# A change to a kernel

A Trainium2 kernel in raw Bass. Each change is traced through the code before it is run; then its result is given, and at the end why.

## The inputs

From the reference program:

~~~python
D_MODEL = 1024
BATCH = 1
SEQ = 512
DEPTH = 2
HEAD_DIM = 64
N_HEADS = D_MODEL // HEAD_DIM
A_KV_HEADS = 4
CMP_BLOCK = 32
CMP_STRIDE = 16
CMP_HIDDEN = 256
SEL_BLOCK = 64
N_SELECT = 16
WINDOW_A = 512
QUERY_BLOCK = 128
B_KV_HEADS = 2
WINDOW_B = 128
N_A_LAYERS = max(1, DEPTH // 2)
D_FF = 2816
CONV_WIDTH = 3
ROPE_THETA = 10000.0
EPS = 1e-6
NEG = -1e30
FORCE = 1e6
A_SPLIT = [N_HEADS * HEAD_DIM] + [A_KV_HEADS * HEAD_DIM] * 6 + [3 * N_HEADS]
A_IN_COLS = sum(A_SPLIT)
N_EVEN = (DEPTH + 1) // 2
N_ODD = DEPTH // 2
BLOCK = 128
A_HEADS = 8
A_KV_HEADS_2 = 2
A_GROUP = A_HEADS // A_KV_HEADS_2
A_HEAD_DIM = D_MODEL // 16
A_WINDOW = 128
A_WIDTH = A_HEADS * A_HEAD_DIM
A_KV_WIDTH = A_KV_HEADS_2 * A_HEAD_DIM
B_WIDTH = D_MODEL // 2
POOL_WINDOWS = (2, 4, 8, 16)
B_GROUPS = len(POOL_WINDOWS)
B_GROUP_DIM = B_WIDTH // B_GROUPS
EVEN_IN = A_WIDTH + 2 * A_KV_WIDTH + B_WIDTH
C_HEADS = 8
C_NOPE = 64
C_ROPE = 32
C_VDIM = 64
C_Q_RANK = D_MODEL // 4
D_BLOCKS = 8
def setup_inputs(seed=0):
    out = dict(first_inputs(seed))
    for name, value in second_inputs(seed + 1).items():
        if name != "x":
            out[name + "_2"] = value
    return out
def setup_inputs(seed=0):
    import zlib
    import numpy as np
    out = dict(_drawn_inputs(seed))
    spreads = {}
    factors = {'norm_attn': 5.98,
     'kv_norm': 8.0,
     'b_sinks': 13.401,
     'e_norm_mix_2': 4.47,
     'e_sink_2': 8.0,
     'e_pool_scale_2': 4.854,
     'o_norm_mix_2': 10.96,
     'o_g_cq_2': 42.315,
     'o_g_ckv_2': 47.186,
     'o_conv_b_2': 23.68,
     'o_lru_ba_2': 200.0,
     'o_lru_bx_2': 64.0,
     'final_norm_2': 23.195,
     'norm_mlp_2': 7.159}
    for name, (base, spread) in spreads.items():
        noise = np.random.default_rng([zlib.crc32(name.encode()), seed]).standard_normal(out[name].shape)
        drawn = base * np.exp(spread * noise) if base else spread * noise
        out[name] = jnp.asarray(drawn.astype(out[name].dtype))
    for name, factor in factors.items():
        out[name] = (out[name] * factor).astype(out[name].dtype)
    return out
~~~

## The kernel

This version passes the check below. Parts that the changes do not touch are left out, as marked.

~~~python
from contextlib import ExitStack
import numpy as np
import concourse.bass as bass
from concourse import mybir
F32 = mybir.dt.float32
F32R = mybir.dt.float32r
BF16 = mybir.dt.bfloat16
ALU = mybir.AluOpType
ACT = mybir.ActivationFunctionType
AX_X = mybir.AxisListType.X
P = 128
SEQ = 512
QT = SEQ // P
DM = 1024
KD = DM // P
HD = 64
# ... lines 17 to 19 left out
UNIT = 16 * P
# ... lines 21 to 27 left out
MLA_HEADS, MLA_NOPE, MLA_ROPE = 8, 64, 32
MLA_QK = MLA_NOPE + MLA_ROPE
# ... lines 30 to 36 left out
PHASES = {
# ... lines 38 to 49 left out
INNER = {
# ... lines 51 to 53 left out
LAST_PHASE = {"nsa": "out", "swa": "out", "even": "out", "odd": "out", "ffn": "out2", "mlp": "out3"}
# ... lines 55 to 61 left out
    for kind in layers:
# ... lines 63 to 67 left out
    for kind in layers:
# ... lines 69 to 86 left out
VEC, VEC_N = vector_columns()
# ... lines 88 to 102 left out
def span(t, n=1):
    return slice(t * P, (t + n) * P)
def build_program(nc, d, layers=LAYERS):
    first, n_units = unit_plan(layers)
    L_END = len(layers)
    with ExitStack() as ctx:
        def sb(name, shape, dt=F32):
            return ctx.enter_context(nc.sbuf_tensor(name, shape, dt))
        def overlay(*groups, size, before=0):
            out = {}
            for group in groups:
                with ExitStack() as part:
                    if before:
                        part.enter_context(nc.sbuf_tensor(f"before_{group[0][0]}", [P, before // 4], F32))
                    for name, shape, dt in group:
                        out[name] = part.enter_context(nc.sbuf_tensor(name, shape, dt))
            if size:
                ctx.enter_context(nc.sbuf_tensor(f"region_{groups[0][0][0]}", [P, size // 4], F32))
# ... lines 121 to 123 left out
        w_raw = [sb(f"w_raw{s}", [P, UNIT]) for s in range(2)]
        w_hi = [sb(f"w_hi{s}", [P, UNIT], F32R) for s in range(2)]
        w_lo = [sb(f"w_lo{s}", [P, UNIT], F32R) for s in range(2)]
        vec = sb("vec", [P, VEC_N])
        cos, sin = sb("cos", [P, SEQ]), sb("sin", [P, SEQ])
        rstd_b = sb("rstd_b", [P, SEQ])
        rstd_t = sb("rstd_t", [P, QT])
        rms_t = sb("rms_t", [P, QT])
        ident = sb("ident", [P, P])
        ident_b = sb("ident_b", [P, P], BF16)
        perm = sb("perm", [P, P])
        perm_m = sb("perm_m", [P, MLA_ROPE])
        masks = sb("masks", [P, 3, P], BF16)
# ... lines 137 to 142 stand in the diff
        neg_max = sb("neg_max", [P, 4])
        row_sum = sb("row_sum", [P, 4])
        inv_sum = sb("inv_sum", [P, 4])
        lru_c = sb("lru_c", [P, 2, 8])
        lat_r = sb("lat_r", [P, 8])
        w2k = sb("w2k", [P, 2, P])
        w2v = sb("w2v", [P, 2, HD])
        cos_c, sin_c = sb("cos_c", [P, CMP_N]), sb("sin_c", [P, CMP_N])
        mask_c = sb("mask_c", [P, SEQ], BF16)
        has_cmp = sb("has_cmp", [P, 1])
        shift = sb("shift", [P, P])
        pick = sb("pick", [4, 2, P])
# ... lines 155 to 211 left out
        sq_all = temps["sq_all"]
        xr_in, xg_z, lru_w = (temps[x] for x in ("xr_in", "xg_z", "lru_w"))
        mla_t, lat_sq, kr_z, lat, mla_v = (temps[x] for x in ("mla_t", "lat_sq", "kr_z", "lat", "mla_v"))
        D = ctx.enter_context(nc.psum_tensor("D", [P, 4, SEQ], F32))
        X = ctx.enter_context(nc.psum_tensor("X", [P, 4, SEQ], F32))
# ... lines 217 to 222 stand in the diff
        counts_in = sem("counts_in")
        w_loaded = [sem("w_loaded0"), sem("w_loaded1")]
        w_high = sem("w_high")
        w_low = sem("w_low")
# ... lines 227 to 232 left out
        squared = sem("squared")
        sums_in = sem("sums_in")
# ... lines 235 to 240 left out
        rstd_x = sem("rstd_x")
        rstd_in = sem("rstd_in")
        mid_high = sem("mid_high")
        mid_low = sem("mid_low")
        conv_tap = sem("conv_tap")
        conv_done = sem("conv_done")
# ... lines 247 to 252 stand in the diff
        v_ready = sem("v_ready")
        q_rot = sem("q_rot")
        q_ready = sem("q_ready")
# ... lines 256 to 319 left out
        splits_before = totals(layers, {kind: 1 for kind in PHASES if kind != "between"})
# ... lines 321 to 337 left out
        wide_before = [sum(wide_norm(m) for m in range(n)) for n in range(L_END + 1)]
# ... lines 339 to 344 left out
        def x_mid(slot):
            return lambda k: (mid[:, slot + k, 0, :], mid[:, slot + k, 1, :])
# ... lines 347 to 382 left out
        def gate_of(t, o, qt, branch):
            c = 3 * (2 * t + o) + 1 + branch
            return gates[:, qt, c:c + 1]
# ... lines 386 to 394 stand in the diff
                               ("shift", shift), ("pick", pick), ("sinks", sinks), ("w2k", w2k), ("w2v", w2v),
                               ("cos_c", cos_c), ("sin_c", sin_c), ("mask_c", mask_c), ("has_cmp", has_cmp),
                               ):
                sp.dma_start(tile[:], d[name]).then_inc(consts_in, 16)
            total = n_units + 1
            with sp.Fori(1, total // 2) as i:
                for s in range(2):
                    sp.wait_ge(w_low, 2 * i + s - 1)
                    sp.dma_start(w_raw[s][:], d["weights"][2 * i + s]).then_inc(w_loaded[s], 16)
            if total % 2:
# ... lines 405 to 411 stand in the diff
        def _(pe):
            def product(out, w, x, start, stop):
                for k, (a, b) in enumerate(((0, 0), (0, 1), (1, 0))):
                    last = nc.tensor.matmul(out, w[a], x[b], start=start and k == 0, stop=stop and k == 2)
                return last
            def unit_arrives(u, i=0):
                pe.wait_ge(w_low, u + 1 + 2 * i)
                if not isinstance(i, int) or u // 2 > 0:
# ... lines 420 to 436 stand in the diff
                if wide_norm(norm):
                    pe.wait_ge(sums_in, wide_before[norm] + 1)
                else:
                    pe.wait_ge(sq_done, norm - wide_before[norm] + 1)
                for t in range(QT):
                    last = nc.tensor.matmul(X[:, 3, t:t + 1], ssum[:, span(t)], ones_col[:, :],
                                            start=True, stop=True)
                last.then_inc(ms_done, 1)
                pe.wait_ge(rstd_done, norm + 1)
                for t in range(QT):
# ... lines 447 to 452 stand in the diff
                for name, count in PHASES[kind]:
                    u0 = at[name]
                    if name in INNER[kind]:
                        done = 0
                        if name == "in0":
                            project(u0, x_norm, norm=l)
                            norm_sums(l)
                            project(u0 + 1, x_norm)
                            done = 2
                        with pe.Fori(0, (count - done) // 2) as i:
                            for j in range(2):
                                project(u0 + done + j, x_norm, i=i)
# ... lines 465 to 470 stand in the diff
            def scores(kind, unit, a):
                t, qt, branch = unit
                par, w = a % 2, len(key_blocks(kind, qt))
# ... lines 474 to 584 left out
            def key_swap(u, pair):
                pe.wait_ge(d_free[u % 2], u // 2 + 1)
                nc.tensor.matmul(X[:, 2 * pair, :], perm[:, :], kz2[:, :], start=True, stop=True).then_inc(k_rot, 1)
# ... lines 588 to 616 left out
            def compressed_hidden(kv, u, middle):
                pair = (u + kv) % 2
# ... lines 619 to 737 left out
            def odd(l, at):
# ... lines 739 to 803 left out
                pe.wait_ge(d_free[u % 2], u // 2 + 1)
                attend("odd", l)
                pe.wait_ge(yd_low, 4)
# ... lines 807 to 812 stand in the diff
                else:
                    programs[kind](l, first[l])
            norm_sums(L_END)
# ... lines 816 to 821 stand in the diff
            def split_high(u, i=0):
                act.wait_ge(w_loaded[u % 2], 16 * (u // 2 + 1 + i))
                if not isinstance(i, int) or u >= 2:
                    act.wait_ge(w_used, u - 1 + 2 * i)
                copy(w_hi[u % 2][:], w_raw[u % 2][:]).then_inc(w_high, 1)
            def high_piece(u, piece):
                if piece == 0:
                    act.wait_ge(w_loaded[u % 2], 16 * (u // 2 + 1))
                    act.wait_ge(w_used, u - 1)
                ins = copy(w_hi[u % 2][:, piece * SEQ:(piece + 1) * SEQ], w_raw[u % 2][:, piece * SEQ:(piece + 1) * SEQ])
                if piece == 3:
                    ins.then_inc(w_high, 1)
            def used(u, i=0):
                act.wait_ge(w_used, u + 1 + 2 * i)
            def gain_high(l, t):
                if layers[l] == "swa":
                    for j in range(2):
                        copy(mid[:, CHUNK + 2 * t + j, 0, :], h[:, 2 * t + j, :],
                             scale=vec[:, bass.ds(VEC["kv_norm"] + 2 * t + j, 1)])
                for j in range(2):
# ... lines 842 to 847 stand in the diff
                nc.scalar.activation(sq_all[:, 2 * t:2 * t + 2, :], h[:, 2 * t:2 * t + 2, :],
                                     ACT.Square).then_inc(squared, 1)
# ... lines 850 to 856 stand in the diff
            def load_tables(l, names=("cos", "sin")):
                for name, tile in zip(names, (cos, sin)):
                    act.dma_start(tile[:], d[name]).then_inc(tables_in, 16)
            def last_phase(l):
                u0 = last_units(l)
                ahead = 2 if layers[l] in TILES else 1
                for n in range(4):
                    if n + ahead <= 4:
                        split_high(u0 + n + ahead)
# ... lines 866 to 874 stand in the diff
                    act.wait_ge(h_scaled, t + 1)
                    if l + 1 < L_END:
                        gain_high(l + 1, t)
                        square(t)
            def ffn_unit(l, u, f, slot, tile, i=0):
                par = f % 2
                w, b = VEC[f"ffn_w{nth[l]}"] + 88, VEC[f"ffn_b{nth[l]}"]
                act.wait_ge(d_free[u % 2], u // 2 + 1 + i)
                for o in range(2):
                    c = tile + o * FFN_TILES + 2 * i
                    ins = nc.scalar.activation(conv_out[:, par, o, :], conv_in[:, par, o, 2:], ACT.Identity,
                                               scale=vec[:, bass.ds(w + c, 1)], bias=vec[:, bass.ds(b + c, 1)])
# ... lines 887 to 890 left out
                copy(mid[:, slot + 2 * i, 0, :], ffn_y[:, par, :]).then_inc(mid_high, 1)
            def mlp_unit(u, m, slot, i=0):
# ... lines 893 to 896 left out
                nc.scalar.activation(mlp_u[:, par], relu_z[:, par], ACT.Square).then_inc(act_step, 1)
                act.wait_ge(act_step, steps.tick())
                copy(mid[:, bass.ds(slot + 4 * i, 2), 0, :], mlp_u[:, par]).then_inc(mid_high, 1)
            def feed_forward(l, kind, at):
                for name, count in PHASES[kind]:
                    u0 = at[name]
                    if name in INNER[kind]:
                        slot, before = INNER[kind][name]
# ... lines 905 to 939 left out
            def compressed_copy(g, turned_in):
                act.wait_ge(c_turned, g + 1)
                copy(c_prob_t[:, g, :], turned_in).then_inc(c_evac, 1)
            def attend(kind, l, u_out):
                units, a0 = attention_units(kind), units_before[l]
                count, per = len(units), QT * BRANCHES[kind]
                for s in range(count + 4):
                    if kind == "nsa" and s in (4, 7):
                        compressed_copy(s // 3 + 1, D[:, 3, :])
                    if 0 <= s - 2 < count:
# ... lines 950 to 954 left out
                        copy(prob_t[:, a % 2, :, 0:w], D[:, 0:2, 0:w]).then_inc(evac, 1)
# ... lines 956 to 967 left out
                    if s >= 4 and (s - 4) % per == per - 1:
                        t = (s - 4) // per
                        act.wait_ge(pv_done, a0 + s - 3)
                        copy(mid[:, t, 0, :], D[:, 2 + t % 2, :]).then_inc(ao_high, 1)
                    if HIGH_STEP <= s < HIGH_STEP + 8:
                        high_piece(u_out + (s - HIGH_STEP) // 4, (s - HIGH_STEP) % 4)
            def queries_out(l, u, n):
# ... lines 975 to 978 left out
                copy(zq[:, :, :], D[:, 2 * s:2 * s + 2, :]).then_inc(d_free[s], 1)
            def key_value(u):
# ... lines 981 to 983 left out
                copy(vz2[:, :], D[:, 2 * s + 1, :]).then_inc(d_free[s], 1)
            def values_out(l, bank):
                act.wait_ge(v_turned, v_before[l] + 1)
                for t in range(QT):
                    ins = copy(va2[:, t, :, :], X[:, bank, span(t)].rearrange("p (g e) -> p g e", g=2),
                               scale=rstd_t[:, t:t + 1])
# ... lines 990 to 992 left out
            def nsa(l, at):
# ... lines 994 to 1001 left out
                for kv in range(2):
                    act.wait_ge(d_free[(u + kv) % 2], (u + kv) // 2 + 1)
                    copy(cmp_x[:, kv, 0], cmp_f[:, kv]).then_inc(cmp_high, 1)
# ... lines 1005 to 1007 left out
                for n in range(2):
                    used(u + n)
                    s = (u + n) % 2
                    copy(kz[:, n], D[:, 2 * s:2 * s + 2, :]).then_inc(d_free[s], 1)
                    split_high(w1 + n)
                split_high(w1 + 2)
                for kv in range(2):
# ... lines 1015 to 1017 left out
                    pair = (w1 + kv) % 2
                    copy(cmp_a[:, kv, :], D[:, 2 * pair, :]).then_inc(d_free[pair], 1)
                    copy(pos_a[0:4, kv, :], D[0:4, 2 * pair + 1, :]).then_inc(d_free[pair], 1)
# ... lines 1021 to 1047 left out
                for t in range(QT):
                    ins = nc.scalar.activation(gates[:, t, :], X[:, 2, t * P:t * P + 48], ACT.Sigmoid,
                                               scale=rstd_t[:, t:t + 1])
# ... lines 1051 to 1063 left out
                for t in range(QT):
                    s = (u + t // 2) % 2
                    ins = copy(vall[:, t], D[:, 2 * s + t % 2, :].rearrange("p (b g e) -> p b g e", b=2, g=4),
                               scale=rstd_t[:, t:t + 1])
# ... lines 1068 to 1088 left out
            def even(l, at):
# ... lines 1090 to 1093 left out
                for n in range(2):
# ... lines 1095 to 1097 left out
                    for g in range(2 * n, 2 * n + 2):
                        act.wait_ge(pool_in, g + 1)
                        copy(mid[:, 4 + g, 0, :], pool_u[:, g % 2, POOL_PAD:POOL_PAD + SEQ]).then_inc(pool_high, 1)
# ... lines 1101 to 1113 left out
            def odd(l, at):
                load_tables(l, ("cos_m", "sin_m"))
                u = at["xr"]
                for n in range(2):
# ... lines 1118 to 1121 left out
                    for j in range(2):
                        t = 2 * n + j
                        ins = nc.scalar.activation(lru_x[:, t, :], xr_in[:, j, 2:2 + SEQ], ACT.Identity,
                                                   scale=vec[:, VEC["conv_w"] + 8 + t:VEC["conv_w"] + 9 + t],
# ... lines 1126 to 1128 left out
                    copy(mid[:, 4 + 2 * n:6 + 2 * n, 0, :], lru_x[:, 2 * n:2 * n + 2, :]).then_inc(lru_high, 1)
# ... lines 1130 to 1136 left out
                for batch in range(2):
# ... lines 1138 to 1155 left out
                    for m in range(4):
# ... lines 1157 to 1162 left out
                        nc.scalar.activation(lru_w[:, 2 * m + 1, :], lru_ri[:, m, 0, :], ACT.Tanh,
                                             scale=lru_c[:, 1, c:c + 1]).then_inc(lru_decay, 1)
# ... lines 1165 to 1168 left out
                for t in range(4):
                    act.wait_ge(yd_done, t + 1)
                    copy(mid[:, 4 + t, 0, :], lru_x[:, t, :]).then_inc(yd_high, 1)
                split_high(at["cq"] + 1)
                act.wait_ge(d_free[at["cq"] % 2], at["cq"] // 2 + 1)
                nc.scalar.activation(lat_sq[:, 0:2, :], lat[:, 0:2, :], ACT.Square).then_inc(lat_sqd, 1)
                split_high(at["ckv"] + 1)
                act.wait_ge(d_free[at["ckv"] % 2], at["ckv"] // 2 + 1)
                nc.scalar.activation(lat_sq[:, 2, :], lat[:, 2, :], ACT.Square).then_inc(lat_sqd, 1)
# ... lines 1178 to 1181 left out
                copy(mid[:, 0:2, 0, :], lat[:, 0:2, :]).then_inc(lat_high, 1)
                act.wait_ge(lat_n, 2)
                copy(mid[:, 2, 0, :], lat[:, 2, :]).then_inc(lat_high, 1)
                u = at["uq"]
                split_high(u + 1)
                for head in range(MLA_HEADS):
# ... lines 1188 to 1191 left out
                    ins = copy(mla_q[0:MLA_QK, head, :], D[0:MLA_QK, 2 * (u % 2) + head % 2, :],
                               scale=float(MLA_QK) ** -0.5)
                    ins.then_inc(mla_z if head < 7 else d_free[u % 2], 1)
                u = at["ukv"]
                for n in range(8):
                    if n < 7:
                        act.wait_ge(mla_out, 7 + n + 1)
                    else:
                        used(u)
                    bank = 2 * (u % 2) + n % 2
                    if n < 4:
                        for o in range(2):
                            ins = copy(mla_k[0:HD, 2 * n + o, :], D[HD * o:HD * o + HD, bank, :])
                    else:
                        ins = copy(mla_v[:, n - 4], D[:, bank, :].rearrange("p (h e) -> p h e", h=MLA_HEADS))
                    ins.then_inc(mla_z if n < 7 else d_free[u % 2], 1)
                act.wait_ge(mla_ready, 1)
                for head in range(MLA_HEADS):
                    ins = copy(mla_k[64:96, head, :], kr_z[64:96, :])
# ... lines 1211 to 1220 stand in the diff
            for l, kind in enumerate(layers):
                if kind in INNER:
                    feed_forward(l, kind, first[l])
                else:
                    programs[kind](l, first[l])
                if l == 0:
                    act.wait_ge(lru_abs, 1)
                    nc.scalar.activation(lru_work[1], lru_work[0], ACT.Exp, scale=-1.0).then_inc(lru_exp, 1)
            rstd_copy(L_END)
# ... lines 1230 to 1235 stand in the diff
            def f(ap):
                return ap.bitcast(F32)
            def low(out, x, high):
                return nc.vector.tensor_tensor(out, x, f(high), ALU.subtract)
            def split_low(u, i=0):
                dve.wait_ge(w_high, u + 1 + 2 * i)
                low(w_lo[u % 2][:], w_raw[u % 2][:], w_hi[u % 2][:]).then_inc(w_low, 1)
            def low_piece(u, piece):
                if piece == 0:
                    dve.wait_ge(w_high, u + 1)
                part = slice(piece * SEQ, (piece + 1) * SEQ)
                ins = low(w_lo[u % 2][:, part], w_raw[u % 2][:, part], w_hi[u % 2][:, part])
                if piece == 3:
                    ins.then_inc(w_low, 1)
            def used(u, i=0):
                dve.wait_ge(w_used, u + 1 + 2 * i)
            def by_rstd(shape):
                return rstd_b[:, :].unsqueeze(1).to_broadcast(shape)
            def gain_low(l, t):
                dve.wait_ge(xg_high, 4 * splits_before[l] + 1 + t)
# ... lines 1256 to 1261 left out
                for j in range(2):
                    ins = nc.vector.scalar_tensor_tensor(
# ... lines 1264 to 1266 left out
            def rstd(norm):
                dve.wait_ge(rms_done, norm + 1)
                nc.vector.reciprocal(rstd_t[:, :], rms_t[:, :]).then_inc(rstd_done, 1)
            def residual(u, t, i=0):
                used(u, i)
                s = u % 2
                tiles = h[:, bass.ds(2 * t, 2), :]
                nc.vector.tensor_tensor(tiles, D[:, 2 * s:2 * s + 2, :], tiles, ALU.add).then_inc(d_free[s], 1)
            def sum_squares(norm, t):
                dve.wait_ge(squared, 4 * wide_before[norm] + t + 1)
                if t == 0:
                    return
# ... lines 1279 to 1284 stand in the diff
                for n in range(4):
                    if n + ahead <= 4:
# ... lines 1287 to 1292 stand in the diff
                if wide_norm(l + 1):
                    sum_squares(l + 1, 3)
            def scale_h(l, t):
                for k in (2 * t, 2 * t + 1):
                    c = GAIN[l] + k
                    ins = nc.vector.scalar_tensor_tensor(h[:, k, :], h[:, k, :], vec[:, c:c + 1], X[:, 2, :],
                                                         ALU.mult, ALU.mult)
                return ins
            def between(l, at):
                rstd(l)
                dve.wait_ge(rstd_x, l + 1)
                for t in range(KD // 2):
                    scale_h(l, t).then_inc(h_scaled, 1)
# ... lines 1306 to 1310 left out
            def ffn_unit(l, u, n, m, tile, ahead, i=0):
# ... lines 1312 to 1318 left out
                for tap in (1, 0):
                    for o in range(2):
                        c = VEC[f"ffn_w{nth[l]}"] + 44 * tap + tile + o * FFN_TILES + 2 * i
                        out = conv_out[:, par, o, :]
                        ins = nc.vector.scalar_tensor_tensor(out, conv_in[:, par, o, tap:tap + SEQ],
# ... lines 1324 to 1340 left out
            def feed_forward(l, kind, at):
                if kind == "ffn":
                    nc.vector.memset(conv_in[:, :, :, 0:2], 0.0)
                for name, count in PHASES[kind]:
                    u0 = at[name]
                    if name in INNER[kind]:
                        _, before = INNER[kind][name]
# ... lines 1348 to 1360 left out
                        if name == "in0":
                            split_low(u0 + 1)
                            rstd(l)
                            dve.wait_ge(rstd_in, splits_before[l] + 1)
# ... lines 1365 to 1381 left out
            def scale_tables(l):
                dve.wait_ge(tables_in, 32 * (tables_before[l] + 1))
                dve.wait_ge(rstd_in, splits_before[l] + 1)
                nc.vector.tensor_tensor(cos[:, :], cos[:, :], rstd_b[:, :], ALU.mult)
                link(nc.vector.tensor_tensor(sin[:, :], sin[:, :], rstd_b[:, :], ALU.mult))
            def write_sink(kind, l, unit, n):
                t, qt, _ = unit
                c, w = 2 * ((units_before[l] + n) % 2), len(key_blocks(kind, qt)) * P
                first_head = SINK0[kind] + 2 * t
                nc.vector.tensor_copy(X[:, c:c + 2, w:w + 1],
                                      sinks[:, first_head:first_head + 2].unsqueeze(2)).then_inc(sink_in, 1)
            def attend(kind, l, u_out, n_late=None, u_late=None):
# ... lines 1394 to 1399 left out
                for s in range(count + 4):
# ... lines 1401 to 1426 left out
                    if s >= 4 and (s - 4) % per == per - 1:
                        t = (s - 4) // per
                        dve.wait_ge(ao_high, tiles_before[l] + t + 1)
                        low(mid[:, t, 1, :], D[:, 2 + t % 2, :], mid[:, t, 0, :]).then_inc(ao_low, 1)
                    if LOW_STEP <= s < LOW_STEP + 8:
                        low_piece(u_out + (s - LOW_STEP) // 4, (s - LOW_STEP) % 4)
            def query_rotary(kind, l, n, pair):
                two, scale = [P, 2, SEQ], HD ** -0.5
# ... lines 1435 to 1442 left out
            def late_rotary(kind, l, n, u, part):
                two, scale = [P, 2, SEQ], HD ** -0.5
# ... lines 1445 to 1456 left out
            def compressed_max(g):
# ... lines 1458 to 1463 left out
                for side in range(2):
                    ins = nc.vector.tensor_tensor(
# ... lines 1466 to 1469 left out
            def compressed_norm(g):
# ... lines 1471 to 1475 left out
                for side in range(2):
                    by_head = c_inv[:, buf].rearrange("p (t s n) -> p t s n", t=QT, s=2)[:, :, side]
                    first_gate = 12 * g + 3 * side
                    ins = nc.vector.tensor_tensor(by_head, by_head, gates[:, :, first_gate:first_gate + 7:6], ALU.mult)
# ... lines 1480 to 1482 left out
            def key_rotary(l, bank):
# ... lines 1484 to 1486 left out
                for g in range(2):
                    for side in range(2):
                        ins = nc.vector.tensor_tensor(kd2[rows_of(side), g, :], rope_t[rows_of(g), 0, :],
                                                      rope_t[rows_of(g), 1, :], ALU.add)
                ins.then_inc(k_ready, 1)
            def nsa(l, at):
# ... lines 1493 to 1501 left out
                for kv in range(2):
# ... lines 1503 to 1506 left out
                    for side in range(2):
                        for odd_tok in range(2):
                            r = rows_of(side)
                            out = cmp_f[rows_of(odd_tok), kv].rearrange("p k (g c) -> p g c k", c=CMP_N)
                            ins = nc.vector.tensor_tensor(
# ... lines 1512 to 1521 left out
                for n in range(2):
                    split_low(w1 + n)
                    dve.wait_ge(k_rot, krope_before[l] + n + 1)
                    two = [P, 2, SEQ]
# ... lines 1526 to 1528 left out
                    for half in range(2):
                        for side in range(2):
                            ins = nc.vector.tensor_tensor(kdup[rows_of(side), half::2, n, :], kt[rows_of(half), 0],
# ... lines 1532 to 1577 left out
            def even(l, at):
# ... lines 1579 to 1619 left out
                for g in range(4):
                    c = VEC["pool_scale"] + g
                    ins = nc.vector.scalar_tensor_tensor(mid[:, 4 + g, 1, :], X[:, g, :], vec[:, c:c + 1],
# ... lines 1623 to 1649 left out
            def odd(l, at):
                nc.vector.memset(xr_in[:, :, 0:2], 0.0)
                nc.vector.memset(xr_in[:, :, SEQ + 2:], 0.0)
                for n in range(2):
                    u = at["xr"] + n
                    split_low(u + 1)
                    if n == 0:
                        rstd(l)
                        dve.wait_ge(rstd_in, splits_before[l] + 1)
# ... lines 1659 to 1663 left out
                    for tap in (0, 1, 3):
                        for j in range(2):
                            t = 2 * n + j
                            c = VEC["conv_w"] + 4 * tap + t
                            ins = nc.vector.scalar_tensor_tensor(lru_x[:, t, :], xr_in[:, j, tap:tap + SEQ],
# ... lines 1669 to 1688 left out
                for t in range(4):
                    dve.wait_ge(yd_high, t + 1)
                    low(mid[:, 4 + t, 1, :], lru_x[:, t, :], mid[:, 4 + t, 0, :]).then_inc(yd_low, 1)
# ... lines 1692 to 1704 left out
                for n, (tiles, gain) in enumerate((((0, 1), VEC["g_cq"]), ((2,), VEC["g_ckv"]))):
# ... lines 1706 to 1709 left out
                    for k, tile in enumerate(tiles):
                        ins = nc.vector.scalar_tensor_tensor(lat[:, tile, :], lat[:, tile, :],
# ... lines 1712 to 1714 left out
                for n, (a, b) in enumerate(((0, 2), (2, 3))):
                    dve.wait_ge(lat_high, n + 1)
                    low(mid[:, a:b, 1, :], lat[:, a:b, :], mid[:, a:b, 0, :]).then_inc(lat_low, 1)
# ... lines 1718 to 1725 left out
                for n in range(4):
                    dve.wait_ge(mla_rot, n + 2)
                    q = mla_q[r, 2 * n:2 * n + 2, :]
                    two = [MLA_ROPE, 2, SEQ]
# ... lines 1730 to 1736 left out
            def lru_constants():
# ... lines 1738 to 1743 left out
                link(nc.vector.tensor_scalar(s2, e, 2.0, None, ALU.add))
                link(nc.vector.reciprocal(rest, s2))
                link(nc.vector.tensor_tensor(z, e, rest, ALU.mult))
                link(nc.vector.tensor_tensor(z2, z, z, ALU.mult))
                link(nc.vector.tensor_scalar(p, z2, 1.0 / 17, None, ALU.mult))
                for k in range(15, 1, -2):
                    link(nc.vector.scalar_tensor_tensor(p, p, 1.0 / k, z2, ALU.add, ALU.mult))
                link(nc.vector.scalar_tensor_tensor(p, p, 1.0, z, ALU.add, ALU.mult))
# ... lines 1752 to 1760 stand in the diff
            programs = {"between": between, "nsa": nsa, "swa": swa, "even": even, "odd": odd}
            for l, kind in enumerate(layers):
                if kind in INNER:
                    feed_forward(l, kind, first[l])
                else:
                    programs[kind](l, first[l])
                if l == 0:
# ... lines 1768 to 1775 stand in the diff
            def link(ins):
                ins.then_inc(pool_step, 1)
                pool.wait_ge(pool_step, steps.tick())
            def add_squares(t):
                link(nc.gpsimd.tensor_tensor(sq[:, :], h[:, t, :], h[:, t, :], ALU.mult))
                return nc.gpsimd.tensor_tensor(ssum[:, :], ssum[:, :], sq[:, :], ALU.add)
            def squares_of_last_phase(l):
                u0 = last_units(l)
                pool.wait_ge(ms_done, l + 1)
                link(nc.gpsimd.memset(ssum[:, :], 0.0))
                with pool.Fori(0, 2) as i:
                    steps.enter(i, 8)
                    for j in range(2):
                        pool.wait_ge(d_free[(u0 + j) % 2], (u0 + j) // 2 + 1 + i)
# ... lines 1790 to 1792 left out
                nc.gpsimd.tensor_scalar(ssum[:, :], ssum[:, :], 1.0, None, ALU.mult).then_inc(sq_done, 1)
# ... lines 1794 to 1801 left out
            for l, kind in enumerate(layers):
                at = first[l]
                if kind == "between":
                    continue
                if kind in INNER:
                    for name, count in PHASES[kind]:
                        if name not in INNER[kind]:
                            continue
                        slot, before = INNER[kind][name]
                        with pool.Fori(0, count // 2) as i:
                            for j in range(2):
                                m = inner_before[l] + before + j
                                buf = (conv_before[l] + before + j if kind == "ffn" else at[name] + j) % 2
# ... lines 1815 to 1820 stand in the diff
    units = []
    def add(*parts):
        unit = np.zeros((P, UNIT), np.float32)
# ... lines 1824 to 1828 left out
    def add_out(w, ks=KD):
        for n in range(4):
            add(unit_of(w[:, n * 256:(n + 1) * 256], 2, ks))
# ... lines 1832 to 1834 left out
    for kind in layers:
        if kind == "nsa":
            w = x["a_w_in"][0]
            q, kc, vc, ks, vs, kw, vw, gl = np.split(w, np.cumsum([DM] + [256] * 6), axis=1)
# ... lines 1839 to 1990 left out
def lay_out(x, layers=LAYERS):
# ... lines 1992 to 2013 left out
~~~

## The check

Each version is built for the chip and then run in the instruction-level simulator with its race detector on. The run must end, and the outputs must be finite and agree with the reference within bounds. A version can fail by a data race, a semaphore race, a deadlock, NaN or inf, wrong values, a read of memory that it has not written, or a refusal by the build. The simulator fills memory that was never written with NaN and refuses most reads of bytes that still belong to an earlier tile.

## Change 1, to the kernel above

~~~diff
--- before.py
+++ after.py
@@ -137,6 +137,7 @@
         M_GE, M_GT, M_LE = range(3)
         ones_col = sb("ones_col", [P, 1])
         warm = sb("warm", [P, 1])
+        idle_x = sb("idle_x", [P, SEQ], BF16)
         sinks = sb("sinks", [P, 24])
         ssum = sb("ssum", [P, SEQ])
         sq = sb("sq", [P, SEQ])
@@ -217,6 +218,13 @@
         def sem(name):
             return ctx.enter_context(nc.semaphore(name))
         vec_in = sem("vec_in")
+        idle_in = sem("idle_in")
+        first_in = sem("first_in")
+        first_high = sem("first_high")
+        first_low = sem("first_low")
+        last_half = sem("last_half")
+        last_added = sem("last_added")
+        h_gained = sem("h_gained")
         x_in = [sem(f"x_in{t}") for t in range(4)]
         consts_in = sem("consts_in")
         tables_in = sem("tables_in")
@@ -247,6 +255,8 @@
         silu_done = sem("silu_done")
         y_done = sem("y_done")
         out_ready = sem("out_ready")
+        last_ready = sem("last_ready")
+        final_x = sem("final_x")
         out_done = sem("out_done")
         k_rot = sem("k_rot")
         k_ready = sem("k_ready")
@@ -386,9 +396,10 @@
         @block.sync
         def _(sp):
             sp.dma_start(vec[:], d["vec"]).then_inc(vec_in, 16)
-            sp.dma_start(w_raw[0][:], d["weights"][0]).then_inc(w_loaded[0], 16)
+            sp.dma_start(w_raw[0][:, 0:UNIT // 2], d["weights"][0, :, 0:UNIT // 2]).then_inc(first_in, 16)
             for t in range(4):
                 sp.dma_start(h[:, 2 * t:2 * t + 2, :], d["x"][:, 2 * t:2 * t + 2, :]).then_inc(x_in[t], 16)
+            sp.dma_start(w_raw[0][:, UNIT // 2:], d["weights"][0, :, UNIT // 2:]).then_inc(w_loaded[0], 16)
             sp.dma_start(w_raw[1][:], d["weights"][1]).then_inc(w_loaded[1], 16)
             for name, tile in (("ident", ident), ("ident_b", ident_b), ("perm", perm),
                                ("perm_m", perm_m), ("masks", masks), ("ones_col", ones_col),
@@ -405,7 +416,10 @@
                 sp.wait_ge(w_low, total - 2)
                 sp.dma_start(w_raw[0][:], d["weights"][total - 1]).then_inc(w_loaded[0], 16)
             for t in range(KD // 2):
-                sp.wait_ge(out_ready, t + 1)
+                if t < KD // 2 - 1:
+                    sp.wait_ge(out_ready, t + 1)
+                else:
+                    sp.wait_ge(last_ready, 1)
                 sp.dma_start(d["out"][:, 2 * t:2 * t + 2, :], h[:, 2 * t:2 * t + 2, :]).then_inc(out_done, 16)
             sp.wait_ge(out_done, 16 * (KD // 2))
         @block.tensor
@@ -420,17 +434,27 @@
                     pe.wait_ge(d_free[u % 2], u // 2 + i)
             def columns(s, c, n=P):
                 return w_hi[s][:, c:c + n], w_lo[s][:, c:c + n]
-            def project(u, x, outs=2, ks=KD, i=0, norm=None, middle=None):
-                unit_arrives(u, i)
+            def project(u, x, outs=2, ks=KD, i=0, norm=None, middle=None, ends=False):
+                if u == 0:
+                    pe.wait_ge(first_low, 1)
+                else:
+                    unit_arrives(u, i)
                 s = u % 2
                 for o in range(outs):
                     if o == 1 and middle is not None:
                         middle()
+                    if o == 1 and u == 0:
+                        unit_arrives(u, i)
                     for k in range(ks):
                         if norm is not None and o == 0 and k % 2 == 0:
                             pe.wait_ge(xg_low, 4 * splits_before[norm] + k // 2 + 1)
                         last = product(D[:, 2 * s + o, :], columns(s, (o * ks + k) * P), x(k), k == 0, k == ks - 1)
+                    if ends and o == 0:
+                        last.then_inc(last_half, 1)
                 last.then_inc(w_used, 1)
+            def keep_busy(n):
+                for _ in range(n):
+                    nc.tensor.matmul(X[:, 0, :], idle_x[:, 0:P], idle_x[:, :], start=True, stop=True)
             def norm_sums(norm):
                 if norm == 0:
                     pe.wait_ge(consts_in, 16 * N_CONST)
@@ -447,6 +471,11 @@
                     last = nc.tensor.matmul(X[:, 2, span(t)], rstd_t[:, t:t + 1].to_broadcast([P, P]),
                                             ident[:, :], start=True, stop=True)
                 last.then_inc(rstd_x, 1)
+                if norm == L_END:
+                    for t in range(QT):
+                        last = nc.tensor.matmul(X[:, 1, span(t)], rstd_t[:, t:t + 1].to_broadcast([P, P]),
+                                                ident[:, :], start=True, stop=True)
+                    last.then_inc(final_x, 1)
             def between(l, at):
                 norm_sums(l)
             def feed_forward(l, kind, at):
@@ -465,6 +494,11 @@
                     else:
                         ks, slot, units = OUTER[kind][name]
                         pe.wait_ge(mid_low, inner_before[l] + units)
+                        if l + 1 == L_END and name == LAST_PHASE[kind]:
+                            for n in range(4):
+                                project(u0 + n, x_mid(slot), ks=ks, ends=n == 3)
+                            keep_busy(10)
+                            continue
                         with pe.Fori(0, 2) as i:
                             for j in range(2):
                                 project(u0 + j, x_mid(slot), ks=ks, i=i)
@@ -807,6 +841,8 @@
                 attention_ends("odd", l)
                 out_product(l, at)
             programs = {"between": between, "nsa": nsa, "swa": swa, "even": even, "odd": odd}
+            pe.wait_ge(idle_in, 1)
+            keep_busy(28)
             for l, kind in enumerate(layers):
                 if kind in INNER:
                     feed_forward(l, kind, first[l])
@@ -816,6 +852,8 @@
         @block.scalar
         def _(act):
             act.wait_ge(vec_in, 16)
+            load_now = vec[:, VEC["eps"]:VEC["eps"] + 1]
+            nc.scalar.activation(warm[:, :], load_now, ACT.Copy)
             steps = Steps()
             def copy(out, in_, **more):
                 return nc.scalar.activation(out, in_, ACT.Copy, **more)
@@ -842,6 +880,12 @@
                     ins = copy(xg[:, 2 * t + j, 0, :], h[:, 2 * t + j, :],
                                scale=vec[:, bass.ds(GAIN[l] + 2 * t + j, 1)])
                 ins.then_inc(xg_high, 1)
+            def final_gains(n):
+                act.wait_ge(squared, 4 * wide_before[L_END] + n + 1)
+                for k in (2 * n, 2 * n + 1):
+                    c = VEC["final"] + k
+                    ins = copy(h[:, k, :], h[:, k, :], scale=vec[:, c:c + 1])
+                ins.then_inc(h_gained, 1)
             def rms(out, sums, n):
                 return nc.scalar.activation(out, sums, ACT.Sqrt, scale=1.0 / n, bias=vec[:, VEC["eps"]:VEC["eps"] + 1])
             def square(t):
@@ -850,7 +894,11 @@
             def rstd_copy(norm):
                 act.wait_ge(ms_done, norm + 1)
                 rms(rms_t[:, :], X[:, 3, 0:QT], DM).then_inc(rms_done, 1)
-                if norm == L_END or layers[norm] == "between":
+                if norm == L_END:
+                    act.wait_ge(final_x, 1)
+                    copy(rstd_b[:, :], X[:, 1, :]).then_inc(rstd_in, 1)
+                    return
+                if layers[norm] == "between":
                     return
                 act.wait_ge(rstd_x, norm + 1)
                 copy(rstd_b[:, :], X[:, 2, :]).then_inc(rstd_in, 1)
@@ -866,9 +914,19 @@
                     if l + 1 < L_END and layers[l + 1] != "between":
                         act.wait_ge(d_free[(u0 + n) % 2], (u0 + n) // 2 + 1)
                         gain_high(l + 1, n)
+                    elif l + 1 == L_END and layers[l] in INNER and n == 3:
+                        for o in range(2):
+                            act.wait_ge(last_added, o + 1)
+                            nc.scalar.activation(sq_all[:, 6 + o, :], h[:, 6 + o, :], ACT.Square).then_inc(squared, 1)
+                            if o == 0:
+                                final_gains(2)
+                        act.wait_ge(squared, 4 * wide_before[L_END] + 5)
+                        final_gains(3)
                     else:
                         act.wait_ge(d_free[(u0 + n) % 2], (u0 + n) // 2 + 1)
                         square(n)
+                        if l + 1 == L_END and n:
+                            final_gains(n - 1)
             def between(l, at):
                 rstd_copy(l)
                 for t in range(KD // 2):
@@ -1211,10 +1269,13 @@
                 ins.then_inc(kr_in, 1)
                 attend("odd", l, at["out"])
                 last_phase(l)
-            split_high(0)
+            act.wait_ge(first_in, 16)
+            copy(w_hi[0][:, 0:UNIT // 2], w_raw[0][:, 0:UNIT // 2]).then_inc(first_high, 1)
             for t in range(KD // 2):
                 act.wait_ge(x_in[t], 16)
                 gain_high(0, t)
+            act.wait_ge(w_loaded[0], 16)
+            copy(w_hi[0][:, UNIT // 2:], w_raw[0][:, UNIT // 2:]).then_inc(w_high, 1)
             for t in range(KD // 2):
                 square(t)
             programs = {"between": between, "nsa": nsa, "swa": swa, "even": even, "odd": odd}
@@ -1230,6 +1291,7 @@
         @block.vector
         def _(dve):
             steps = Steps()
+            nc.vector.memset(idle_x[:, :], 0.0).then_inc(idle_in, 1)
             def link(ins):
                 ins.then_inc(dve_step, 1)
                 dve.wait_ge(dve_step, steps.tick())
@@ -1279,6 +1341,24 @@
                 link(nc.vector.tensor_tensor(sq_all[:, 0:2, :], sq_all[:, 0:2, :], sq_all[:, 2 * t:2 * t + 2, :], ALU.add))
                 if t == 3:
                     nc.vector.tensor_tensor(ssum[:, :], sq_all[:, 0, :], sq_all[:, 1, :], ALU.add).then_inc(sums_in, 1)
+            def last_residual(u):
+                s = u % 2
+                first_square = 4 * wide_before[L_END] + 4
+                for o in range(2):
+                    if o == 0:
+                        dve.wait_ge(last_half, 1)
+                    else:
+                        used(u)
+                    k = 6 + o
+                    nc.vector.tensor_tensor(h[:, k, :], D[:, 2 * s + o, :], h[:, k, :], ALU.add).then_inc(last_added, 1)
+                    if o == 0:
+                        link(nc.vector.tensor_tensor(ssum[:, :], sq_all[:, 0, :], sq_all[:, 1, :], ALU.add))
+                    dve.wait_ge(squared, first_square + o)
+                    ins = nc.vector.tensor_tensor(ssum[:, :], ssum[:, :], sq_all[:, k, :], ALU.add)
+                    if o == 0:
+                        link(ins)
+                    else:
+                        ins.then_inc(sums_in, 1)
             def last_phase(l):
                 u0 = last_units(l)
                 ahead = 2 if layers[l] in TILES else 1
@@ -1287,6 +1367,9 @@
                         split_low(u0 + n + ahead)
                     if wide_norm(l + 1) and n:
                         sum_squares(l + 1, n - 1)
+                    if l + 1 == L_END and layers[l] in INNER and n == 3:
+                        last_residual(u0 + n)
+                        return
                     residual(u0 + n, n)
                     if l + 1 < L_END and layers[l + 1] != "between":
                         gain_low(l + 1, n)
@@ -1752,9 +1835,12 @@
                 link(nc.vector.scalar_tensor_tensor(p, p, 2.0, top, ALU.mult, ALU.add))
                 nc.vector.tensor_scalar(minus, p, -LRU_C, None, ALU.mult)
                 link(nc.vector.tensor_scalar(plus, p, LRU_C, None, ALU.mult))
-            split_low(0)
+            dve.wait_ge(first_high, 1)
+            low(w_lo[0][:, 0:UNIT // 2], w_raw[0][:, 0:UNIT // 2], w_hi[0][:, 0:UNIT // 2]).then_inc(first_low, 1)
             for t in range(KD // 2):
                 gain_low(0, t)
+            dve.wait_ge(w_high, 1)
+            low(w_lo[0][:, UNIT // 2:], w_raw[0][:, UNIT // 2:], w_hi[0][:, UNIT // 2:]).then_inc(w_low, 1)
             for t in range(KD // 2):
                 sum_squares(0, t)
             dve.wait_ge(consts_in, 16 * N_CONST)
@@ -1768,8 +1854,12 @@
                     lru_constants()
             rstd(L_END)
             dve.wait_ge(rstd_x, L_END + 1)
-            for t in range(KD // 2):
-                scale_h(L_END, t).then_inc(out_ready, 1)
+            two = [P, 2, SEQ]
+            for t in range(KD // 2 - 1):
+                pair = h[:, 2 * t:2 * t + 2, :]
+                dve.wait_ge(h_gained, t + 1)
+                nc.vector.tensor_tensor(pair, pair, X[:, 2, :].unsqueeze(1).to_broadcast(two),
+                                        ALU.mult).then_inc(out_ready, 1)
         @block.gpsimd
         def _(pool):
             steps = Steps()
@@ -1815,6 +1905,11 @@
                                 inner_low(kind, m, slot + j * (1 if kind == "ffn" else 2), i)
                 if not wide_norm(l + 1):
                     squares_of_last_phase(l)
+            pool.wait_ge(rstd_in, splits_before[L_END] + 1)
+            pool.wait_ge(h_gained, KD // 2)
+            pair = h[:, KD - 2:KD, :]
+            nc.gpsimd.tensor_tensor(pair, pair, rstd_b[:, :].unsqueeze(1).to_broadcast([P, 2, SEQ]),
+                                    ALU.mult).then_inc(last_ready, 1)
 def unit_of(w, outs, ks):
     return w.reshape(ks, P, outs, P).transpose(1, 2, 0, 3).reshape(P, outs * ks * P)
 def pack_weights(x, layers):
~~~

### Trace

1. The hunks, in order.
 - `idle_x`: [P, 512] BF16 in SBUF, 1 KiB per partition.
 - Nine new semaphores: `idle_in`, `first_in`, `first_high`, `first_low`, `last_half`, `last_added`, `h_gained`, `last_ready`, `final_x`.
 - Sync: unit 0 of the weights arrives as two halves. The last output DMA waits on `last_ready`.
 - Tensor: `project` treats u == 0 specially and gains `ends`. `keep_busy` writes X bank 0. `norm_sums(L_END)` also fills X bank 1. The last phase is unrolled.
 - Scalar: a Copy into `warm`, `final_gains` scaling h in place, `rstd_copy(L_END)` through bank 1, a new tail for `last_phase`, and unit 0 split in halves.
 - Vector: a memset of `idle_x`, `last_residual`, unit 0 low parts in halves, and final products for three pairs.
 - GpSimd: the final product for h tiles 6 and 7.

2. Unit 0 loading. UNIT = 2048, so the halves are columns 0:1024 and 1024:2048. The first adds 16 to `first_in`, the second 16 to `w_loaded[0]`. Scalar waits `first_in` 16, copies the first half, and later waits `w_loaded[0]` 16 for the second. Unit 2 waits `w_loaded[0]` for 16*(1+1) = 32, so the count still agrees. Each semaphore has one DMA in flight here. The reload of `w_raw[0]` waits `w_low` 2*1+0-1 = 1, incremented by the second-half `low`. The Trainium skill's page on VectorE's neighbour, the TensorE page, gives ScalarE and VectorE strict FIFO queues, so the first-half `low` is finished too, and it followed the scalar copy through `first_high`.

3. Unit 0 on Tensor. Output o = 0 with ks = 8 uses columns (0*8+k)*128, ending at 1024, exactly the first half. `first_low` covers both `w_hi` and `w_lo`, since Vector waited `first_high`. At o = 1 `unit_arrives(0)` waits `w_low` 1 before columns 1024 on. Could a `middle` of `norm_sums(0)` block? It needs `sums_in` and `rstd_done`; the printed start of Vector gets there from DMA, scalar copies and constants, none waiting on Tensor. Could a loop call `project` with base u == 0 and a symbolic i, skipping the wait on later trips? The printed `in0` path peels its unit 0; the opening lines of the mixer layers are left out, so nothing printed shows such a call.

4. `keep_busy(28)`. Vector memsets all 512 columns and raises `idle_in`; Tensor waits 1. Operands are BF16 [P,128] and [P,512], output 512 fp32, one bank. Does bank 0 meet another engine's access? At the start, other engines touch X only after products or `norm_sums` that follow in Tensor's queue. MATMULs complete in program order, as the Trainium skill's TensorE page states. The late ten follow the last projection, and a feed-forward layer's printed norm traffic uses banks 2 and 3. Mixer readers of bank 0 fed earlier phases through waits.

5. Unrolled last phase. Units u0..u0+3 with i = 0 wait `w_low` u+1 and `d_free[u % 2]` u//2, the same values as the old two trips of two. `w_used` still rises four times. For n = 3, o = 0, the last matmul raises `last_half` to 1 and o = 1 raises `w_used`.

6. `last_residual`. After `last_half`, Vector reads D bank 2s while Tensor writes bank 2s+1, so the banks differ. After `used(u)`, it reads bank 2s+1. `d_free` is not raised for this unit. Who waits for it? Scalar's branch for n = 3 uses `last_added`, and Tensor has no later unit. GpSimd's `squares_of_last_phase` runs only for a non-wide norm, and the old code squared on Scalar for this norm, consistent with a wide one. No stranded wait appears.

7. Squares. Put W = 4*wide_before[L_END]. Scalar raises `squared` to W+1, W+2, W+3 for n = 0, 1, 2, then W+4 and W+5 for tiles 6 and 7. Vector does `sum_squares` t = 0, 1, 2, waiting W+1..W+3. Its pair addition is linked before `ssum = sq_all[0] + sq_all[1]`, which is linked too. Then it waits W+4, adds tile 6 and links, then W+5 for tile 7 and raises `sums_in`. The extra fifth increment has no later norm to disturb. The return skips `sum_squares(…, 3)`, so `sums_in` rises once.

8. `final_gains`. n = 1 calls gains(0), waiting W+1; n = 2 calls gains(1), waiting W+2; n = 3 calls gains(2) after square 6, waiting W+3, then gains(3) after W+5. Does any in-place write catch a reader? Vector's residual on each tile is complete by `d_free` or `last_added`, and the square reading it has completed by the wait. Vector's sums use `sq_all`, not h. `h_gained` ends at 4. A last layer outside INNER would leave it at 3; the layer list is left out, but the inputs end with `norm_mlp_2` and `final_norm_2`, which fits a feed-forward end. `VEC["final"]` is defined in unprinted lines.

9. The end cycle. Scalar's last branch waits on Vector's additions and on its own squares; Vector waits `squared`; Tensor waits `sums_in`; Scalar then does `rms`, Vector the reciprocal, Tensor the broadcasts to banks 2 and 1. Scalar waits `final_x` and reads bank 1 while Vector reads bank 2. Each broadcast comes after `rstd_done`. There is no cycle.

10. Final products. Vector multiplies pairs 0, 1, 2 after `rstd_x` and `h_gained` 1, 2, 3, with one PSUM input. GpSimd waits `rstd_in` at splits_before[L_END]+1, one raise per non-between layer plus the final one, and `h_gained` 4. Its operands are h and `rstd_b`, both SBUF, legal for it. Earlier `rstd_b` readers precede the activations that fed the last phase. Sync waits `out_ready` 1, 2, 3 and `last_ready` 1, so all four stores leave after their products. The value h*gain*rstd is unchanged up to rounding.

11. `warm` is written from the eps column after `vec_in` 16. The SBUF growth is 1 KiB; the total cannot be formed. Nine semaphores join a list whose left-out part is short against the 256 on the core, of which some are reserved.

12. Weighing: no printed line yields a fault. The riskiest new access is Scalar's in-place scaling of h, closed by `act.wait_ge(squared, …)`. Next is the half-ready unit 0, closed by `unit_arrives` at o == 1. The remaining doubt is the unprinted users of unit 0 and the space total. The forecast is a pass.

Verdict before the run: it passes the check (chance of passing: 82 in 100).

### Result

The version passed the check.

## Why change 1 passed

A near version failed with a data race:

~~~text
PsumBankConflict: PSUM bank conflict (core 0): DVE READ(X) and the earlier Activation READ(X) both use PSUM bank 6, partitions 0-31, and nothing orders them: the earlier instruction is Activation instruction #1134 and engine DVE is only synchronized with Activation instructions through #1133.
Prior Instruction I-10975 : ACT Activation wait:S[rstd_x]>=10 out=[dt.float32@rstd_b_set:[[512, 128], [1, 512]]] in=[dt.float32@X_set+1024:[[2048, 128], [1, 512]], 0, 1, 0] func=ActivationFunctionType.Copy  update:S[rstd_in]++1
[cut]
~~~

From that version to this one:

~~~diff
--- before.py
+++ after.py
@@ -257,4 +257,5 @@
         out_ready = sem("out_ready")
         last_ready = sem("last_ready")
+        final_x = sem("final_x")
         out_done = sem("out_done")
         k_rot = sem("k_rot")
@@ -471,4 +472,9 @@
                                             ident[:, :], start=True, stop=True)
                 last.then_inc(rstd_x, 1)
+                if norm == L_END:
+                    for t in range(QT):
+                        last = nc.tensor.matmul(X[:, 1, span(t)], rstd_t[:, t:t + 1].to_broadcast([P, P]),
+                                                ident[:, :], start=True, stop=True)
+                    last.then_inc(final_x, 1)
             def between(l, at):
                 norm_sums(l)
@@ -890,6 +896,6 @@
                 rms(rms_t[:, :], X[:, 3, 0:QT], DM).then_inc(rms_done, 1)
                 if norm == L_END:
-                    act.wait_ge(rstd_x, norm + 1)
-                    copy(rstd_b[:, :], X[:, 2, :]).then_inc(rstd_in, 1)
+                    act.wait_ge(final_x, 1)
+                    copy(rstd_b[:, :], X[:, 1, :]).then_inc(rstd_in, 1)
                     return
                 if layers[norm] == "between":
~~~

The fragile place is the final norm, where two engines need the same broadcast at once. Vector multiplies pairs 0 to 2 by `X[:, 2, :]`. GpSimd cannot read PSUM (a rule of the Trainium skill's PSUM page), so here Scalar copies the broadcast into `rstd_b` for the last pair.

The near version took both reads from `X[:, 2, :]`, each released by `rstd_x`. With D's four banks first, that slice is bank 6. The message names a DVE read of X and the Activation copy at `X_set+1024`, waiting on `rstd_x` at 10, with nothing ordering them. The Vector instruction is not printed; it is likely one of the final products. The deciding rule is that two engines may not use one bank and quadrant unordered, reads included. The message applies it, and the PSUM page states it.

This version lets Tensor write a second broadcast to `X[:, 1, span(t)]`, raise `final_x`, and has Scalar run `copy(rstd_b[:, :], X[:, 1, :])` after `act.wait_ge(final_x, 1)`. Vector keeps bank 6 and Scalar reads bank 5.

Before the change, `rstd_copy(L_END)` returned early, so Scalar made no such read. How the near version behaves on a chip is not run.

The trace in hindsight. The forecast was right. Step 9 decided it: "reads bank 1 while Vector reads bank 2". Step 12 nevertheless named the in-place scaling of h as the riskiest access, where the near run points at the bank split.

Step 3 is false in "none waiting on Tensor": `rstd_done` needs `rms_done`, and Scalar raises that after `act.wait_ge(ms_done, norm + 1)`, which Tensor increments. It still closes, since the same `norm_sums` issues those matmuls before waiting on `rstd_done`.

Step 8 inferred the last layer's kind from input names, and step 6 inferred a wide final norm. Steps 3, 8 and 11 rested on left-out openings of mixer layers, `VEC["final"]`, the space total and the semaphore list. The pass settles these for this configuration in the simulator.

To carry over. When a change gives a second engine a read of a PSUM result that another engine also reads, check that the two reads are ordered or lie in different banks (or different quadrants), even though neither writes.
